# A change to a kernel

A Trainium2 kernel in raw Bass. Each change is traced through the code before it is run; then its result is given, and at the end why.

## The inputs

From the reference program:

~~~python
D_MODEL = 1024
BATCH = 1
SEQ = 256
DEPTH = 1
CHUNK = 64
N_ATTN_HEADS = 8
HEAD_DIM = 64
D_ATTN = N_ATTN_HEADS * HEAD_DIM
LEFT_CHUNKS = 8
BAND = (LEFT_CHUNKS + 1) * CHUNK
REL_MAX = 128
REL_MIN = -(CHUNK - 1)
N_REL = REL_MAX - REL_MIN + 1
D_CONV = D_MODEL - D_ATTN
CONV_WIDTH = 31
D_MIX = D_ATTN + D_CONV
D_IN_COLS = 3 * D_ATTN + 2 * D_CONV
N_EXPERTS = 32
TOP_K = 4
D_EXPERT = D_MODEL
SWIGLU_ALPHA = 1.702
SWIGLU_LIMIT = 7.0
RMS_EPS = 1e-5
LN_EPS = 1e-5
kernel_name = "hymba_conformer_chunkattn_moe_block"
_drawn_inputs = setup_inputs
def setup_inputs(seed: int = 0) -> dict:
    key = jax.random.key(seed)
    ks = jax.random.split(key, 20)
    f32 = jnp.float32
    L = DEPTH
    def nrm(k, shape, scale):
        return scale * jax.random.normal(k, shape, f32)
    return {
        "x": nrm(ks[0], (BATCH, SEQ, D_MODEL), 1.0),
        "norm_mix_g": 1.0 + nrm(ks[1], (L, D_MODEL), 0.02),
        "w_in": nrm(ks[2], (L, D_MODEL, D_IN_COLS), D_MODEL ** -0.5),
        "conv_dw_w": nrm(ks[3], (L, CONV_WIDTH, D_CONV), CONV_WIDTH ** -0.5),
        "conv_dw_b": nrm(ks[4], (L, D_CONV), 0.02),
        "conv_ln_g": 1.0 + nrm(ks[5], (L, D_CONV), 0.02),
        "conv_ln_b": nrm(ks[6], (L, D_CONV), 0.02),
        "rel_bias": nrm(ks[7], (L, N_ATTN_HEADS, N_REL), 0.1),
        "w_out": nrm(ks[8], (L, D_MIX, D_MODEL), D_MIX ** -0.5),
        "norm_ffn_g": 1.0 + nrm(ks[9], (L, D_MODEL), 0.02),
        "router_w": nrm(ks[10], (L, D_MODEL, N_EXPERTS), D_MODEL ** -0.5),
        "router_b": nrm(ks[11], (L, N_EXPERTS), 0.01),
        "exp_w_gate": nrm(ks[12], (L, N_EXPERTS, D_MODEL, D_EXPERT), D_MODEL ** -0.5),
        "exp_b_gate": nrm(ks[13], (L, N_EXPERTS, D_EXPERT), 0.02),
        "exp_w_up": nrm(ks[14], (L, N_EXPERTS, D_MODEL, D_EXPERT), D_MODEL ** -0.5),
        "exp_b_up": nrm(ks[15], (L, N_EXPERTS, D_EXPERT), 0.02),
        "exp_w_down": nrm(ks[16], (L, N_EXPERTS, D_EXPERT, D_MODEL), D_EXPERT ** -0.5),
        "exp_b_down": nrm(ks[17], (L, N_EXPERTS, D_MODEL), 0.02),
        "norm_final_g": 1.0 + nrm(ks[18], (D_MODEL,), 0.02),
    }
def setup_inputs(seed=0):
    import zlib
    import numpy as np
    out = dict(_drawn_inputs(seed))
    spreads = {}
    factors = {'exp_b_gate': 6.565, 'exp_b_up': 8.0, 'exp_b_down': 6.317, 'norm_final_g': 2.904}
    for name, (base, spread) in spreads.items():
        noise = np.random.default_rng([zlib.crc32(name.encode()), seed]).standard_normal(out[name].shape)
        drawn = base * np.exp(spread * noise) if base else spread * noise
        out[name] = __import__('jax').numpy.asarray(drawn.astype(out[name].dtype))
    for name, factor in factors.items():
        out[name] = (out[name] * factor).astype(out[name].dtype)
    return out
~~~

## The kernel

This version passes the check below. Parts that the changes do not touch are left out, as marked.

~~~python
from contextlib import ExitStack
import concourse.bass as bass
from concourse import mybir
P = 128
F32 = mybir.dt.float32
I32 = mybir.dt.int32
U32 = mybir.dt.uint32
ALU = mybir.AluOpType
ACT = mybir.ActivationFunctionType
AX = mybir.AxisListType
D = 1024
T = 256
KT = D // P
TT = T // P
HEADS, HD = 8, 64
D_ATTN = HEADS * HD
D_CONV = 512
CC = D_CONV // P
TAPS = 31
PAD = TAPS - 1
E = 32
TOPK = 4
CAP = 64
EXTRA = T // CAP - 1
PAIRS = E // 2
LIMIT = 7.0
ALPHA = 1.702
PIECES = 4
PK = KT // PIECES
WARM_UP = 8
HEAD_START = 10
EPS = 1e-5
MASKED = -1e30
HB = 512
class Steps:
    def __init__(self, eng, sem):
        self.eng, self.sem, self.n = eng, sem, 0
    def mark(self, ins):
        ins.then_inc(self.sem, 1)
        self.n += 1
        return self.n
    def wait(self, n=None):
        self.eng.wait_ge(self.sem, self.n if n is None else n)
def build_block(nc, a, out):
    with ExitStack() as ctx:
        def sb(name, shape, dt=F32):
            return ctx.enter_context(nc.sbuf_tensor(name, shape, dt))
        def psum(name, shape):
            return ctx.enter_context(nc.psum_tensor(name, shape, F32))
        def sem(name):
            return ctx.enter_context(nc.semaphore(name))
        y = psum("y", [P, 2 * TT, HB])
        b4, b5, b6, b7 = (psum(f"b{i}", [P, HB]) for i in range(4, 8))
        bank = [b4, b5, b6, b7]
        hb = [b5, b6]
        slot = sb("slot", [P, 5, KT, D])
        GATE, UP, DOWN = (0, 3), (1, 4), 2
        work = sb("work", [P, 6392])
        h2 = sb("h2", [P, TT, D])
# ... lines 60 to 64 left out
        ident = ident_w[:]
        ones = sb("ones", [P, P])
        before = sb("before", [P, P])
        iota = sb("iota", [P, T + 1])
        bias_gu = sb("bias_gu", [P, HB])
        rank = sb("rank", [P, TT, E])
        share = sb("share", [P, TT, E])
# ... lines 72 to 74 left out
        def part(t, at, shape):
            n = 1
            for s in shape:
                n *= s
            v = t[:, at:at + n]
            if len(shape) == 1:
                return v
            names = "abc"[:len(shape)]
            return v.rearrange(f"p ({' '.join(names)}) -> p {' '.join(names)}",
                               **{c: s for c, s in zip(names[1:], shape[1:])})
        xg = part(work, 0, [KT, 2 * CAP])
# ... lines 86 to 90 left out
        sel = part(work, 4216, [TT, 2 * CAP])
        wsel = part(work, 4472, [TT, 3 * CAP])
        wselT = part(work, 4856, [2, T])
# ... lines 94 to 106 left out
        junk = [h2[:, 1, 0:HB], h2[:, 1, HB:D], probsT[:].rearrange("p h k -> p (h k)")[:, 0:HB],
                part(work, 4216, [HB])]
        sgate = part(h2f, 1024, [CC, T])
        lnrow = part(h2f, 1024, [CC, T])
        probs = part(late, 0, [2, 3 * P])
        sumsq = part(late, 0, [T])
        lgT = part(work, 2048, [T])
        lg = part(work, 2304, [TT, E])
        hit = part(work, 2368, [TT * TOPK, E])
        whit = part(work, 2624, [TT * TOPK, E])
        mask = part(work, 2880, [TT, E])
        mask3 = part(work, 2048, [TT, EXTRA * E])
        w_conv = slot[:, 4].rearrange("p a b -> p (a b)").rearrange("p (c k n) -> p c k n", c=CC, k=KT)
        w_qk = slot[:, 3].rearrange("p a b -> p (a b)").rearrange("p (c k n) -> p c k n", c=4, k=KT)
        w_out = slot[:, 4]
        s2 = slot[:, 2].rearrange("p a b -> p (a b)")
        w_v = s2[:, 0:4096].rearrange("p (k n) -> p k n", k=KT)
        qkT = s2[:, 4096:6144].rearrange("p (c w t) -> p c w t", c=4, w=2)
        relb = s2[:, 6144:8192].rearrange("p (h k) -> p h k", h=HEADS)
        wselT_more = part(slot[:, 3, 0], 0, [2, T])
        yg_more = part(slot[:, 3, 1], 0, [2, HB])
        outb = slot[:, 0].rearrange("p a b -> p (a b)")[:, 0:TT * D].rearrange("p (t d) -> p t d", t=TT)
        g_mix = cols[:, 0:KT]
        dw = cols[:, KT:KT + CC * TAPS].rearrange("p (c k) -> p c k", c=CC)
        c0 = KT + CC * TAPS
# ... lines 132 to 136 left out
        topw = sm[:, 36:44].rearrange("p (t k) -> p t k", t=TT)
        topi = sb("topi", [P, TT, 8], U32)
        topf = sm[:, 44:52].rearrange("p (t k) -> p t k", t=TT)
        wsum = sm[:, 52:54]
        rstd_col = sm[:, 59:61]
        dummy = sm[0:1, 61:63]
        code_e, code_c, thresh, flag, place = (sm[:, 54 + i:55 + i] for i in range(5))
        onehot = part(work, 2048 + TT * EXTRA * E, [EXTRA * E])
        d_cols, d_qk, d_v, d_wout, d_rel, d_small, d_gffn, d_bias, d_yg, d_gfin, d_out = (
            sem(f"d_{n}") for n in ("cols", "qk", "v", "wout", "rel", "small", "gffn",
                                    "bias", "yg", "gfin", "out"))
        d_xT = [sem(f"d_xT{h}") for h in range(2)]
        d_conv = [sem(f"d_conv{c}") for c in range(CC + 1)]
        d_slot = [[sem(f"d_slot{s}{q}") for q in range(PIECES)] for s in range(5)]
        ident_ready, const_ready, cleared = sem("ident_ready"), sem("const_ready"), sem("cleared")
        norm_ready, col_mm, col_ready, gate_in, seed_mm, relb_ready, sumsq_ready, lgt_read, gained, rms_ready = (
            sem(n) for n in ("norm_ready", "col_mm", "col_ready", "gate_in", "seed_mm", "relb_ready", "sumsq_ready", "lgt_read", "gained",
                              "rms_ready"))
        pool_step, dve_step, act_step = sem("pool_step"), sem("dve_step"), sem("act_step")
        dve_tail, dve_over = sem("dve_tail"), sem("dve_over")
        sq_ready, ssum_done, var_ready, sd_ready = (sem(n) for n in ("sq_ready", "ssum_done", "var_ready", "sd_ready"))
        hT_ready, conv_mm, sgate_ready, conv_read = (sem(n) for n in ("hT_ready", "conv_mm", "sgate_ready", "conv_read"))
        qk_mm, qk_ready, v_mm, v_ready = (sem(n) for n in ("qk_mm", "qk_ready", "v_mm", "v_ready"))
        acc_ready, mu_mm, cent_ready, lnsq_ready, lnv_mm, lnv_ready, lnsd_ready, xn_ready, lnsig_ready, conv_ready = (
            sem(n) for n in ("acc_ready", "mu_mm", "cent_ready", "lnsq_ready", "lnv_mm", "lnv_ready",
                             "lnsd_ready", "xn_ready", "lnsig_ready", "conv_ready"))
        score_mm, score_read, max_ready, exp_ready, rden_ready, probs_ready, probsT_mm, probsT_ready, av_mm, av_ready = (
            sem(n) for n in ("score_mm", "score_read", "max_ready", "exp_ready", "rden_ready", "probs_ready", "probsT_mm",
                             "probsT_ready", "av_mm", "av_ready"))
        out_mm, ssq_ready, ms_ready, rms_sd, h2_ready, h2T_mm, h2T_act, h2T_dve, lg_mm, lgT_ready, lgt_mm = (
            sem(n) for n in ("out_mm", "ssq_ready", "ms_ready", "rms_sd", "h2_ready", "h2T_mm", "h2T_act",
                             "h2T_dve", "lg_mm", "lgT_ready", "lgt_mm"))
        top_shift, top_exp, mask_ready, rank_mm, cnt_mm, flag_ready, place_mm, onehot_ready, list_mm, meta_ready = (
            sem(n) for n in ("top_shift", "top_exp", "mask_ready", "rank_mm", "cnt_mm", "flag_ready",
                             "place_mm", "onehot_ready", "list_mm", "meta_ready"))
        gate_mm, up_mm, hidT_mm, down_mm, gath_mm, wselT_mm, fin_mm = (
            sem(n) for n in ("gate_mm", "up_mm", "hidT_mm", "down_mm", "gath_mm", "wselT_mm", "fin_mm"))
        gate_ready, up_ready, part_ready, hid_ready, pick_ready, sel_ready, wsel_ready, xg_ready = (
            sem(n) for n in ("gate_ready", "up_ready", "part_ready", "hid_ready", "pick_ready", "sel_ready",
                             "wsel_ready", "xg_ready"))
        sig_ready, hidT_ready, wselT_ready, yg_ready = (
            sem(n) for n in ("sig_ready", "hidT_ready", "wselT_ready", "yg_ready"))
# ... lines 179 to 184 left out
        N_LIST = EXTRA * E
        def more_passes(eng, body):
            eng.wait_ge(meta_ready, 1)
            count = eng.value_load(meta[0:1, 2 * N_LIST:2 * N_LIST + 1], min_val=0, max_val=N_LIST)
            with eng.If(count > 0):
                with eng.Fori(0, count) as m:
                    body(m)
            return count
        def expert_of(eng, m):
            return eng.value_load(meta[0:1, bass.ds(m, 1)], min_val=0, max_val=E - 1)
        def place_of(eng, m):
            return eng.value_load(meta[0:1, bass.ds(m + N_LIST, 1)], min_val=CAP, max_val=CAP * EXTRA)
# ... lines 197 to 200 left out
            def load(kind, e, s, pieces=range(PIECES), wait=None):
                src = a[kind][bass.ds(e, 1)].rearrange("o (k p) n -> p (o k) n", p=P)
                for q in pieces:
                    if wait:
                        sp.wait_ge(wait[0], wait[1] + q)
                    k = slice(q * PK, (q + 1) * PK)
                    sp.dma_start(slot[:, s, k], src[:, k]).then_inc(d_slot[s][q], 16)
# ... lines 208 to 239 left out
            def next_gate(n, j):
                load("w_gate", n + 2, GATE[j], wait=(gate_mm, n * PIECES + 1))
            def next_up(n, j):
                load("w_up", n + 2, UP[j], wait=(up_mm, n * PIECES + 1))
            def next_down(n):
                load("w_down", n + 1, DOWN, wait=(down_mm, n * PIECES + 1))
# ... lines 246 to 261 left out
            def weights_again(m):
                e = expert_of(sp, m)
                sp.wait_ge(down_mm, PIECES * E)
                sp.wait_ge(o_scat, m + 1)
                for k, kind in enumerate(("w_gate", "w_up", "w_down")):
                    src = a[kind][bass.ds(e, 1)].rearrange("o (k p) n -> p (o k) n", p=P)
                    sp.dma_start(slot[:, k], src).then_inc(o_slot[k], 16)
# ... lines 269 to 279 left out
            def one(ins):
                st.mark(ins)
                st.wait()
# ... lines 283 to 305 left out
        def _(act):
            s = nc.scalar
            def table(func, n):
                s.activation(dummy[:, 1:2], dummy[:, 0:1], func).then_inc(act_step, 1)
                act.wait_ge(act_step, n)
# ... lines 311 to 324 left out
            def exps(h):
                p, q = h % 2, 2 * (h % 2)
                act.wait_ge(max_ready, h + 1)
                s.activation(probs[:, p, 0:T], probs[:, p, 0:T], ACT.Exp, bias=negmax[:, q:q + 1],
                             accum_out=den[:, q:q + 1])
                s.activation(probs[:, p, T:3 * P], probs[:, p, T:3 * P], ACT.Exp, bias=negmax[:, q + 1:q + 2],
                             accum_out=den[:, q + 1:q + 2]).then_inc(exp_ready, 1)
            def normalise(h):
                p, q = h % 2, 2 * (h % 2)
                act.wait_ge(exp_ready, h + 1)
                act.wait_ge(rden_ready, h + 1)
                s.activation(probs[:, p, 0:T], probs[:, p, 0:T], ACT.Copy, scale=rden[:, q:q + 1])
                s.activation(probs[:, p, T:3 * P], probs[:, p, T:3 * P], ACT.Copy,
                             scale=rden[:, q + 1:q + 2]).then_inc(probs_ready, 1)
            def probs_T_out(c):
                for h in (2 * c, 2 * c + 1):
                    act.wait_ge(probsT_mm, h + 1)
                    s.activation(probsT[:, h % 2], hb[h % 2][:, 0:3 * P], ACT.Copy).then_inc(probsT_ready, 1)
            def values_out(c):
                act.wait_ge(av_mm, c + 1)
                s.activation(mixT[:, c], b7[:, (c % 2) * T:(c % 2 + 1) * T], ACT.Copy).then_inc(av_ready, 1)
            for c in range(HEADS // 2):
                pair_of_heads = (2 * c, 2 * c + 1)
# ... lines 348 to 367 left out
            for t in range(TT):
                for h in range(2):
                    n = 2 * t + h
                    act.wait_ge(gained, n + 1)
                    s.activation(junk[n], y[:, n], ACT.Square,
                                 accum_out=ssq[:, n:n + 1]).then_inc(ssq_ready, 1)
                act.wait_ge(ms_ready, t + 1)
                s.activation(rstd[:, t:t + 1], rstd[:, t:t + 1], ACT.Sqrt).then_inc(rms_sd, 1)
                act.wait_ge(h2T_mm, 2 * t + 1)
                s.activation(hT[:, 0:4, t * P:(t + 1) * P], b4[:].rearrange("p (k n) -> p k n", k=4),
                             ACT.Copy).then_inc(h2T_act, 1)
                act.wait_ge(rms_ready, t + 1)
                act.wait_ge(h2T_mm, 2 * t + 2)
                s.activation(h2[:, t], h2[:, t], ACT.Copy, scale=rstd[:, t:t + 1]).then_inc(h2_ready, 1)
            table(ACT.Exp, 5)
            act.wait_ge(top_shift, TT)
            s.activation(topw, topw, ACT.Exp).then_inc(top_exp, 1)
            table(ACT.Sigmoid, 6)
            act.wait_ge(wselT_mm, 1)
            s.activation(wselT.rearrange("p o t -> p (o t)"), b5[:], ACT.Copy).then_inc(wselT_ready, 1)
            def gate_and_hidden(n):
                act.wait_ge(gate_ready, n + 1)
                s.activation(sig, gate, ACT.Sigmoid, scale=ALPHA).then_inc(sig_ready, 1)
                act.wait_ge(hidT_mm, n + 1)
                s.activation(hidT.rearrange("p a b -> p (a b)"), b5[:], ACT.Copy).then_inc(hidT_ready, 1)
            def weights_T(n, src):
                act.wait_ge(wselT_mm, n)
                s.activation(wselT.rearrange("p o t -> p (o t)"), src, ACT.Copy).then_inc(wselT_ready, 1)
            with act.Fori(0, PAIRS - 1) as i:
                for j in range(2):
                    gate_and_hidden(i * 2 + j)
                act.wait_ge(down_mm, (i + 1) * (2 * PIECES))
                s.activation(yg[:, 0], b6[:], ACT.Copy)
                s.activation(yg[:, 1], b7[:], ACT.Copy).then_inc(yg_ready, 1)
                weights_T(i + 2, b5[:])
            gate_and_hidden(E - 2)
            weights_T(PAIRS + 1, b6[:])
            gate_and_hidden(E - 1)
            act.wait_ge(down_mm, E * PIECES)
            s.activation(yg[:, 0], b6[:], ACT.Copy).then_inc(yg_ready, 1)
            def again(m):
                act.wait_ge(o_wselT_mm, m + 1)
                s.activation(wselT_more.rearrange("p o t -> p (o t)"), b7[:], ACT.Copy).then_inc(o_wselT, 1)
                act.wait_ge(o_gread, m + 1)
                s.activation(sig, gate, ACT.Sigmoid, scale=ALPHA).then_inc(o_sig, 1)
                act.wait_ge(o_hidT_mm, m + 1)
                s.activation(hidT.rearrange("p a b -> p (a b)"), b5[:], ACT.Copy).then_inc(o_hidT, 1)
                act.wait_ge(o_down, m + 1)
                s.activation(yg_more[0:CAP, 0], b6[0:CAP], ACT.Copy)
                s.activation(yg_more[CAP:P, 1], b7[CAP:P], ACT.Copy).then_inc(o_yg, 1)
            more_passes(act, again)
            table(ACT.Sqrt, 7)
# ... lines 420 to 428 left out
        def _(dve):
# ... lines 430 to 446 left out
            def conv_in(c):
                dve.wait_ge(conv_mm, c + 1)
                v.tensor_tensor(sgate[:, c], bank[c][:, T:2 * T], rstd_row, ALU.mult).then_inc(gate_in, 1)
                n = st.mark(v.tensor_tensor(padded[:, c, PAD:PAD + T], bank[c][:, 0:T], rstd_row, ALU.mult))
                st.wait(n)
            def conv_gate(c):
                dve.wait_ge(sgate_ready, c + 1)
                v.tensor_tensor(padded[:, c, PAD:PAD + T], padded[:, c, PAD:PAD + T], sgate[:, c],
                                ALU.mult).then_inc(conv_read, 1)
# ... lines 456 to 472 left out
            order += lanes[1][len(lanes[0]) - HEAD_START:]
            def taps(first, count):
                for c, k in order[first:first + count]:
                    tap(c, k)
                return first + count
            def qk_out(c):
                dve.wait_ge(qk_mm, c + 1)
                v.tensor_tensor(qkT[:, c], b4[:].rearrange("p (w t) -> p w t", w=2),
                                rstd_row.unsqueeze(1).to_broadcast([P, 2, T]), ALU.mult).then_inc(qk_ready, 1)
            def softmax_in(h):
                p, q = h % 2, 2 * (h % 2)
# ... lines 484 to 488 left out
                v.scalar_tensor_tensor(out=probs[:, p, T:3 * P], in0=hb[p][:, T:3 * P], scalar=HD ** -0.5,
                                       in1=relb[:, h, P:T], op0=ALU.mult, op1=ALU.add).then_inc(score_read, 1)
                dve.wait_ge(score_read, h + 1)
                v.tensor_reduce(negmax[:, q:q + 1], probs[:, p, 0:T], AX.X, ALU.max, negate=True)
                v.tensor_reduce(negmax[:, q + 1:q + 2], probs[:, p, T:3 * P], AX.X, ALU.max,
                                negate=True).then_inc(max_ready, 1)
            def softmax_sum(h):
                q = 2 * (h % 2)
                dve.wait_ge(exp_ready, h + 1)
                v.reciprocal(rden[:, q:q + 2], den[:, q:q + 2]).then_inc(rden_ready, 1)
            conv_in(0)
            n = 0
            conv_gate(0)
            dve.wait_ge(col_mm, 1)
            v.tensor_copy(rstd_col, b6[:, 0:2]).then_inc(col_ready, 1)
            for c, some in ((1, 9), (2, 13), (3, 13)):
                n = taps(n, some)
                conv_in(c)
                n = taps(n, 1)
                conv_gate(c)
            n = taps(n, 36)
            dve.wait_ge(relb_ready, 1)
            for c in range(HEADS // 2):
                qk_out(c)
                n = taps(n, 4)
                for h in (2 * c, 2 * c + 1):
                    softmax_in(h)
                n = taps(n, 5)
                for h in (2 * c, 2 * c + 1):
                    softmax_sum(h)
                n = taps(n, 6)
            dve.wait_ge(acc_ready, CC)
            dve.wait_ge(mu_mm, 1)
            for c in range(CC):
                v.scalar_tensor_tensor(out=acc[:, c], in0=b4[:, 0:T], scalar=-1.0 / D_CONV, in1=acc[:, c],
                                       op0=ALU.mult, op1=ALU.add).then_inc(cent_ready, 1)
            dve.wait_ge(lnv_mm, 1)
            v.tensor_scalar(lnrow[:, 0], b4[:, T:2 * T], 1.0 / D_CONV, EPS, ALU.mult, ALU.add).then_inc(lnv_ready, 1)
            dve.wait_ge(lnsd_ready, 1)
            st.mark(v.reciprocal(lnrow[:, 0], lnrow[:, 0]))
# ... lines 529 to 546 left out
            def times_gain(t):
                for h in range(2):
                    dve.wait_ge(out_mm, 2 * t + h + 1)
                    v.tensor_tensor(h2[:, t, h * HB:(h + 1) * HB], y[:, 2 * t + h], gain_ffn[:, h * HB:(h + 1) * HB],
                                    ALU.mult).then_inc(gained, 1)
            def second_rms(t):
                dve.wait_ge(ssq_ready, 2 * t + 2)
                st.mark(v.tensor_tensor(rstd[:, t:t + 1], ssq[:, 2 * t:2 * t + 1], ssq[:, 2 * t + 1:2 * t + 2], ALU.add))
                st.wait()
                v.tensor_scalar(rstd[:, t:t + 1], rstd[:, t:t + 1], 1.0 / D, EPS, ALU.mult,
                                ALU.add).then_inc(ms_ready, 1)
            def second_rms_inverse(t):
                dve.wait_ge(rms_sd, t + 1)
                v.reciprocal(rstd[:, t:t + 1], rstd[:, t:t + 1]).then_inc(rms_ready, 1)
            def h2T_out(t):
                dve.wait_ge(h2T_mm, 2 * t + 2)
                v.tensor_copy(hT[:, 4:8, t * P:(t + 1) * P],
                              b5[:].rearrange("p (k n) -> p k n", k=4)).then_inc(h2T_dve, 1)
            def logits_T(t):
                dve.wait_ge(lg_mm, t + 1)
                v.tensor_copy(lgT[:, t * P:(t + 1) * P], b6[:, t * P:(t + 1) * P]).then_inc(lgT_ready, 1)
            def top(t):
                dve.wait_ge(lgt_mm, t + 1)
                v.tensor_reduce(lg[:, t], b7[:, t * P:(t + 1) * P].rearrange("p (q e) -> p e q", q=4), AX.X,
                                ALU.add).then_inc(lgt_read, 1)
                dve.wait_ge(lgt_read, t + 1)
                dve.wait_ge(rms_ready, t + 1)
                st.mark(v.scalar_tensor_tensor(out=lg[:, t], in0=lg[:, t], scalar=rstd[:, t:t + 1], in1=router_b[:],
                                               op0=ALU.mult, op1=ALU.add))
# ... lines 576 to 582 left out
            def chosen(t, found):
                st.wait(found)
                st.mark(v.tensor_copy(topf[:, t], topi[:, t, 0:TOPK]))
                st.wait()
                st.mark(v.tensor_tensor(hit4[:, t], iota[:, 0:E].unsqueeze(1).to_broadcast([P, TOPK, E]),
                                        topf[:, t].unsqueeze(2).to_broadcast([P, TOPK, E]), ALU.is_equal))
                st.wait()
                v.tensor_reduce(mask[:, t], hit4[:, t].rearrange("p k e -> p e k"), AX.X, ALU.add).then_inc(mask_ready, 1)
            times_gain(0)
            second_rms(0)
            second_rms_inverse(0)
            h2T_out(0)
            times_gain(1)
            logits_T(0)
            second_rms(1)
            h2T_out(1)
            second_rms_inverse(1)
            found = top(0)
            logits_T(1)
            chosen(0, found)
            chosen(1, top(1))
            dve.wait_ge(mask_ready, TT)
            v.tensor_copy(mask3.rearrange("p t (c e) -> p t c e", c=EXTRA),
                          mask.unsqueeze(2).to_broadcast([P, TT, EXTRA, E])).then_inc(mask_ready, 1)
            dve.wait_ge(top_exp, 1)
            st.mark(v.tensor_reduce(wsum, topw, AX.X, ALU.add))
            st.wait()
            st.mark(v.reciprocal(wsum, wsum))
            st.wait()
            st.mark(v.tensor_tensor(topw, topw, wsum.unsqueeze(2).to_broadcast([P, TT, TOPK]), ALU.mult))
            st.wait()
            dve.wait_ge(rank_mm, 1)
            st.mark(v.scalar_tensor_tensor(out=rank[:, :, 0:E], in0=b6[:, T:T + TT * E].rearrange("p (t e) -> p t e", t=TT),
                                           scalar=1.0, in1=mask, op0=ALU.add, op1=ALU.mult))
            st.wait()
            def build_sel(e, places, width):
                k = width // CAP
                return v.tensor_tensor(
                    sel[:, :, 0:width].rearrange("p t (k c) -> p t k c", k=k),
                    places.unsqueeze(1).unsqueeze(1).to_broadcast([P, TT, k, CAP]),
                    rank[:, :, bass.ds(e, k)].unsqueeze(3).to_broadcast([P, TT, k, CAP]), ALU.is_equal)
            def build_wsel(e, k):
                v.tensor_tensor(wsel[:, :, 0:k * CAP].rearrange("p t (k c) -> p t k c", k=k),
                                sel[:, :, 0:k * CAP].rearrange("p t (k c) -> p t k c", k=k),
                                share[:, :, bass.ds(e, k)].unsqueeze(3).to_broadcast([P, TT, k, CAP]), ALU.mult)
                return v.tensor_tensor(wsel[:, :, 2 * CAP:3 * CAP], sel[:, :, 0:CAP],
                                       share[:, :, bass.ds(e, 1)].to_broadcast([P, TT, CAP]), ALU.mult)
            def build_pick(e, j):
                src = ident_w[:, bass.ds(e, 4, E)]
                return v.tensor_copy(pick[:, j], src.unsqueeze(2).to_broadcast([P, 4, CAP]))
            build_sel(0, iota[:, 1:CAP + 1], 2 * CAP).then_inc(sel_ready, 1)
            dve.wait_ge(cnt_mm, 1)
            v.tensor_scalar(flag[0:N_LIST], b7[0:N_LIST, 0:1], thresh[0:N_LIST], None, ALU.is_gt).then_inc(flag_ready, 1)
            st.mark(v.tensor_tensor(whit4, hit4, topw.unsqueeze(3).to_broadcast([P, TT, TOPK, E]), ALU.mult))
            st.wait()
            v.tensor_reduce(share[:, :, 0:E], whit4.rearrange("p t k e -> p t e k"), AX.X, ALU.add)
            st.mark(v.memset(wsel, 0.0))
            st.wait()
            v.tensor_copy(wsel[:, :, 0:E], share[:, :, 0:E])
            v.tensor_copy(wsel[:, :, 2 * CAP:2 * CAP + E], share[:, :, 0:E]).then_inc(wsel_ready, 1)
            dve.wait_ge(gath_mm, 1)
            v.tensor_copy(xg[:, 0:4].rearrange("p a b -> p (a b)"), b4[:]).then_inc(xg_ready, 1)
            for j in range(2):
                ins = build_pick(j, j)
            ins.then_inc(pick_ready, 1)
            dve.wait_ge(place_mm, 1)
            v.tensor_scalar(onehot[0:N_LIST], iota[0:N_LIST, 0:N_LIST], b7[0:N_LIST, 1:2], flag[0:N_LIST],
                            ALU.is_equal, ALU.mult).then_inc(onehot_ready, 1)
            dve.wait_ge(gath_mm, 2)
            v.tensor_copy(xg[:, 4:8].rearrange("p a b -> p (a b)"), b6[:]).then_inc(xg_ready, 1)
            dve.wait_ge(list_mm, 1)
            v.tensor_copy(meta[0:1, 0:2 * N_LIST + 1], b7[0:1, 8:8 + 2 * N_LIST + 1]).then_inc(meta_ready, 1)
            def hidden(n, meanwhile=None):
                dve.wait_ge(gate_mm, (n + 1) * PIECES)
                v.tensor_scalar(gate, b4[:], LIMIT, None, ALU.min).then_inc(gate_ready, 1)
                if meanwhile:
                    meanwhile()
                dve.wait_ge(sig_ready, n + 1)
                v.tensor_tensor(sig, gate, sig, ALU.mult).then_inc(part_ready, 1)
                dve.wait_ge(up_mm, (n + 1) * PIECES)
                v.tensor_scalar(up, b5[:], LIMIT, -LIMIT, ALU.min, ALU.max).then_inc(up_ready, 1)
                dve.wait_ge(part_ready, n + 1)
                dve.wait_ge(up_ready, n + 1)
                v.scalar_tensor_tensor(out=hid, in0=up, scalar=1.0, in1=sig, op0=ALU.add,
                                       op1=ALU.mult).then_inc(hid_ready, 1)
            def weights_of(i):
                dve.wait_ge(wselT_mm, i + 1)
                dve.wait_ge(sel_ready, i + 1)
                build_wsel(i * 2, 2).then_inc(wsel_ready, 1)
            with dve.Fori(0, PAIRS - 1) as i:
                weights_of(i)
                def next_sel():
                    dve.wait_ge(wsel_ready, i + 2)
                    build_sel(i * 2 + 2, iota[:, 1:CAP + 1], 2 * CAP).then_inc(sel_ready, 1)
                hidden(i * 2, next_sel)
                hidden(i * 2 + 1)
                for k in range(2):
                    dve.wait_ge(gath_mm, i * 2 + 3 + k)
                    v.tensor_copy(xg[:, 4 * k:4 * k + 4].rearrange("p a b -> p (a b)"), b4[:]).then_inc(xg_ready, 1)
                for j in range(2):
                    ins = build_pick(i * 2 + 2 + j, j)
# ... lines 684 to 687 left out
            dve.wait_ge(down_mm, E * PIECES)
            v.tensor_copy(yg[:, 1], b7[:]).then_inc(yg_ready, 1)
            def again(m):
                e = expert_of(dve, m)
                first = place_of(dve, m)
                dve.wait_ge(o_scat, m + 1)
                dve.wait_ge(pick_ready, PAIRS)
                build_sel(e, iota[:, bass.ds(first + 1, CAP)], CAP).then_inc(dve_over, 1)
                build_pick(e, 0)
                dve.wait_ge(dve_over, m + 1)
# ... lines 698 to 725 left out
        def _(pe):
            def mm(o, l, r, start, stop=False, **kw):
                return pe.matmul(o, l, r, start=start, stop=stop, skip_group_check=True, **kw)
            def seed(h):
                for k in range(4 * h, 4 * h + 4):
                    for t in range(TT):
                        last = pe.matmul(y[:, 2 * t + h, (k % 4) * P:(k % 4 + 1) * P], xT[:, k, t * P:(t + 1) * P],
                                         ident, start=k % 4 == 0, stop=k % 4 == 3, is_transpose=True,
                                         skip_group_check=True)
                return last
            def conv_proj(c, ks):
                for w in range(2):
                    for k in ks:
                        if c == 0 and w == 0:
                            pe.wait_ge(hT_ready, k + 1)
                        last = mm(bank[c][:, w * T:(w + 1) * T], w_conv[:, c, k, w * P:(w + 1) * P], hT[:, k],
                                  w == 0 and k == 0, w == 1 and k == KT - 1)
                return last
# ... lines 744 to 773 left out
            def qk_proj(c):
                for w in range(2):
                    for k in range(KT):
                        last = mm(b4[:, w * T:(w + 1) * T], w_qk[:, c, k, w * P:(w + 1) * P], hT[:, k],
                                  k == 0, k == KT - 1)
                last.then_inc(qk_mm, 1)
            def scores(h):
                c, lo, b = h // 2, (h % 2) * HD, hb[h % 2]
                r = slice(lo, lo + HD)
                mm(b[:, 0:T], qkT[r, c, 0, P:T], qkT[r, c, 1, 0:T], True, True)
                mm(b[:, T:3 * P], qkT[r, c, 0, 0:P], qkT[r, c, 1, 0:P], True, True).then_inc(score_mm, 1)
            def probs_T(h):
                pe.wait_ge(probs_ready, h + 1)
                for o, i in ((0, T), (P, 0), (T, P)):
                    last = pe.transpose(hb[h % 2][:, o:o + P], probs[:, h % 2, i:i + P], ident)
                last.then_inc(probsT_mm, 1)
            def weigh_values(c):
                at = (c % 2) * T
                for k in range(TT):
                    for p in range(2):
                        r, hd = slice(p * HD, p * HD + HD), (2 * c + p) * HD
                        last = mm(b7[r, at + k * P:at + T], val[:, k, hd:hd + HD],
                                  probsT[:, p, k * T:T + k * P], k == 0, k == 1)
                last.then_inc(av_mm, 1)
            def out_part(k, t, h):
                return mm(y[:, 2 * t + h], mixT[:, k, t * P:(t + 1) * P], w_out[:, k, h * HB:(h + 1) * HB], False,
                          k == 2 * CC - 1)
            def out_all(k):
                for t in range(TT):
                    for h in range(2):
                        out_part(k, t, h)
# ... lines 805 to 852 left out
            def h2_T(t):
                for k in range(KT):
                    if k % 4 == 0:
                        pe.wait_ge(gained, 2 * t + k // 4 + 1)
                    last = pe.transpose(bank[k // 4][:, (k % 4) * P:(k % 4 + 1) * P],
                                        h2[:, t, k * P:(k + 1) * P], ident)
                    if k % 4 == 3:
                        last.then_inc(h2T_mm, 1)
            def router(t):
                pe.wait_ge(h2T_act, t + 1)
                pe.wait_ge(h2T_dve, t + 1)
                pe.wait_ge(d_small, 32)
                for r in range(2):
                    for q in range(4):
                        k = 4 * r + q
                        last = mm(b6[32 * q:32 * q + 32, t * P:(t + 1) * P], router_w[:, k],
                                  hT[:, k, t * P:(t + 1) * P], r == 0, r == 1)
                last.then_inc(lg_mm, 1)
            def router_T(t):
                pe.wait_ge(lgT_ready, t + 1)
                if t >= 1:
                    pe.wait_ge(lgt_read, t)
                pe.transpose(b7[:, t * P:(t + 1) * P], lgT[:, t * P:(t + 1) * P], ident).then_inc(lgt_mm, 1)
# ... lines 876 to 898 left out
            def gather(k, o, width):
                n = HB // width
                for kk in range(n):
                    for t in range(TT):
                        f = (k + kk) * P
                        last = mm(o[:, kk * width:(kk + 1) * width], h2[:, t, f:f + P], sel[:, t, 0:width],
                                  t == 0, t == TT - 1)
                return last
            def weigh_T(o):
                for order in range(2):
                    for t in range(TT):
                        at = (order * TT + t) * P
                        last = pe.transpose(o[:, at:at + P], wsel[:, t, order * CAP:order * CAP + P], ident)
                return last
            def k_tiles(w, waits, count, product, pieces=PIECES):
                for k in range(KT):
                    for wait in waits.get(k, ()):
                        pe.wait_ge(*wait)
                    last = product(k, w[:, k])
                    if (k + 1) % (KT // pieces) == 0:
                        last.then_inc(count, 1)
            def project(o, lhs, w, waits, bias, j, count, pieces=PIECES):
                for h in range(2):
                    mm(o[h * CAP:(h + 1) * CAP, :], pick[:, j, bias + h], bias_gu[:], True)
                def product(k, wk):
                    for h in range(2):
                        last = mm(o[h * CAP:(h + 1) * CAP, :], lhs(k), wk[:, h * HB:(h + 1) * HB], False, k == KT - 1)
                    return last
                k_tiles(w, waits, count, product, pieces)
            def down(outs, w, waits, j, count, pieces=PIECES):
                def product(k, wk):
                    for h in range(2):
                        q = h ^ j
                        last = mm(outs[h][q * CAP:(q + 1) * CAP, :],
                                  hidT[:, k % 4, (k // 4) * CAP:(k // 4 + 1) * CAP],
                                  wk[:, h * HB:(h + 1) * HB], k == 0, k == KT - 1)
                    return last
                k_tiles(w, waits, count, product, pieces)
            def hid_T(o):
                for c in range(4):
                    last = pe.transpose(o[:, c * P:(c + 1) * P], hid[:, c * P:(c + 1) * P], ident)
                return last
            def scatter(h, ts, weights=wselT, rows=slice(0, P), outputs=yg):
                for t in ts:
                    last = mm(y[:, 2 * t + h], weights[rows, h, t * P:(t + 1) * P], outputs[rows, h], False)
                return last
            pe.wait_ge(h2_ready, TT)
            pe.wait_ge(sel_ready, 1)
            gather(0, b4, 2 * CAP).then_inc(gath_mm, 1)
            pe.wait_ge(flag_ready, 1)
            mm(b7[0:N_LIST, 1:2], before[0:N_LIST, 0:N_LIST], flag[0:N_LIST], True, True).then_inc(place_mm, 1)
            gather(4, b6, 2 * CAP).then_inc(gath_mm, 1)
            pe.wait_ge(onehot_ready, 1)
            mm(b7[0:1, 8:8 + N_LIST], code_e[0:N_LIST], onehot[0:N_LIST], True, True)
            mm(b7[0:1, 8 + N_LIST:8 + 2 * N_LIST], code_c[0:N_LIST], onehot[0:N_LIST], True, True)
            mm(b7[0:1, 8 + 2 * N_LIST:9 + 2 * N_LIST], flag[0:N_LIST], ones[0:N_LIST, 0:1], True,
               True).then_inc(list_mm, 1)
            pe.wait_ge(wsel_ready, 1)
            weigh_T(b5).then_inc(wselT_mm, 1)
            pe.wait_ge(d_bias, 16)
            def loaded(sl, count):
                return {q * PK: [(d_slot[sl][q], count * 16)] for q in range(PIECES)}
            def gate_up(i, j, between=()):
                def tokens(k):
                    return xg[:, k, j * CAP:(j + 1) * CAP]
                waits = loaded(GATE[j], i + 1)
                if j == 0:
                    pe.wait_ge(pick_ready, i + 1)
                    pe.wait_ge(xg_ready, i * 2 + 1)
                    waits[KT // 2].append((xg_ready, i * 2 + 2))
                project(b4, tokens, slot[:, GATE[j]], waits, 0, j, gate_mm)
                for wait in between:
                    pe.wait_ge(*wait)
                project(b5, tokens, slot[:, UP[j]], loaded(UP[j], i + 1), 2, j, up_mm)
            with pe.Fori(0, PAIRS - 1) as i:
                gate_up(i, 0, [(wselT_ready, i + 1)])
                pe.wait_ge(d_yg, 32)
                scatter(0, range(TT))
                pe.wait_ge(hid_ready, i * 2 + 1)
                hid_T(b5).then_inc(hidT_mm, 1)
                scatter(1, range(TT))
                pe.wait_ge(hidT_ready, i * 2 + 1)
# ... lines 981 to 984 left out
                pe.wait_ge(gate_ready, i * 2 + 2)
                gather(0, b4, 2 * CAP).then_inc(gath_mm, 1)
                pe.wait_ge(hid_ready, i * 2 + 2)
                hid_T(b5).then_inc(hidT_mm, 1)
                pe.wait_ge(xg_ready, i * 2 + 3)
                gather(4, b4, 2 * CAP).then_inc(gath_mm, 1)
                pe.wait_ge(hidT_ready, i * 2 + 2)
                down((b6, b7), slot[:, DOWN], loaded(DOWN, i * 2 + 2), 1, down_mm)
                pe.wait_ge(wsel_ready, i + 2)
                weigh_T(b5).then_inc(wselT_mm, 1)
            gate_up(PAIRS - 1, 0, [(wselT_ready, PAIRS)])
            scatter(0, range(TT))
            pe.wait_ge(hid_ready, E - 1)
            hid_T(b5).then_inc(hidT_mm, 1)
            scatter(1, range(TT)).then_inc(o_scat, 1)
            pe.wait_ge(wsel_ready, PAIRS + 1)
            weigh_T(b6).then_inc(wselT_mm, 1)
            gate_up(PAIRS - 1, 1, [(hidT_ready, E - 1)])
            pe.wait_ge(wselT_ready, PAIRS + 1)
            down((b6, b7), slot[:, DOWN], loaded(DOWN, E - 1), 0, down_mm)
            pe.wait_ge(hid_ready, E)
            hid_T(b5).then_inc(hidT_mm, 1)
            pe.wait_ge(hidT_ready, E)
            down((b6, b7), slot[:, GATE[0]], loaded(GATE[0], PAIRS + 1), 1, down_mm)
# ... lines 1009 to 1032 left out
_SHAPES = ["xT", "cols", "w_conv", "w_qk", "w_v", "relb", "w_out", "gain_ffn", "router_w", "router_b", "bias_gu",
# ... lines 1034 to 1037 left out
    def columns(v):
        return v.reshape(-1, P).T
    def rows(v):
        return np.ascontiguousarray(np.broadcast_to(v, (P, v.shape[-1])))
    w = w_in[0].reshape(KT, P, -1).transpose(1, 0, 2)
    q, k, v, conv, gate = (w[:, :, i * HB:(i + 1) * HB] for i in range(5))
    def pairs(l, r):
        return np.ascontiguousarray(np.stack(
            [np.concatenate([l[:, :, c * P:(c + 1) * P], r[:, :, c * P:(c + 1) * P]], axis=2) for c in range(4)]))
# ... lines 1047 to 1049 left out
    taps = conv_dw_w[0].T.reshape(CC, P, TAPS).transpose(1, 0, 2).reshape(P, CC * TAPS)
# ... lines 1051 to 1061 left out
def kernel(**inputs):
# ... lines 1063 to 1068 left out
    for name in _SHAPES:
        v = np.ascontiguousarray(laid[name])
        arrays[f"in_{name}"] = v
        args[name] = nc.dram_tensor(f"in_{name}", v.shape, mybir.dt.from_np(v.dtype), kind="ExternalInput").ap()
    out = nc.dram_tensor("out_y", (T, D), F32, kind="ExternalOutput").ap()
# ... lines 1074 to 1077 left out
~~~

## The check

Each version is built for the chip and then run in the instruction-level simulator with its race detector on. The run must end, and the outputs must be finite and agree with the reference within bounds. A version can fail by a data race, a semaphore race, a deadlock, NaN or inf, wrong values, a read of memory that it has not written, or a refusal by the build. The simulator fills memory that was never written with NaN and refuses most reads of bytes that still belong to an earlier tile.

## Change 1, to the kernel above

~~~diff
--- before.py
+++ after.py
@@ -116,6 +116,7 @@
         whit = part(work, 2624, [TT * TOPK, E])
         mask = part(work, 2880, [TT, E])
         mask3 = part(work, 2048, [TT, EXTRA * E])
+        xtok = part(work, 1024, [D])
         w_conv = slot[:, 4].rearrange("p a b -> p (a b)").rearrange("p (c k n) -> p c k n", c=CC, k=KT)
         w_qk = slot[:, 3].rearrange("p a b -> p (a b)").rearrange("p (c k n) -> p c k n", c=4, k=KT)
         w_out = slot[:, 4]
@@ -149,9 +150,9 @@
         d_conv = [sem(f"d_conv{c}") for c in range(CC + 1)]
         d_slot = [[sem(f"d_slot{s}{q}") for q in range(PIECES)] for s in range(5)]
         ident_ready, const_ready, cleared = sem("ident_ready"), sem("const_ready"), sem("cleared")
-        norm_ready, col_mm, col_ready, gate_in, seed_mm, relb_ready, sumsq_ready, lgt_read, gained, rms_ready = (
+        norm_ready, col_mm, col_ready, gate_in, seed_mm, relb_ready, sumsq_ready, lgt_read, gained, rms_ready, xtok_dve, xtok_act, xtokT_mm = (
             sem(n) for n in ("norm_ready", "col_mm", "col_ready", "gate_in", "seed_mm", "relb_ready", "sumsq_ready", "lgt_read", "gained",
-                              "rms_ready"))
+                              "rms_ready", "xtok_dve", "xtok_act", "xtokT_mm"))
         pool_step, dve_step, act_step = sem("pool_step"), sem("dve_step"), sem("act_step")
         dve_tail, dve_over = sem("dve_tail"), sem("dve_over")
         sq_ready, ssum_done, var_ready, sd_ready = (sem(n) for n in ("sq_ready", "ssum_done", "var_ready", "sd_ready"))
@@ -383,8 +384,10 @@
             act.wait_ge(top_shift, TT)
             s.activation(topw, topw, ACT.Exp).then_inc(top_exp, 1)
             table(ACT.Sigmoid, 6)
+            act.wait_ge(gath_mm, 2)
+            s.activation(xtok[:, HB:D], b6[:], ACT.Copy).then_inc(xtok_act, 1)
             act.wait_ge(wselT_mm, 1)
-            s.activation(wselT.rearrange("p o t -> p (o t)"), b5[:], ACT.Copy).then_inc(wselT_ready, 1)
+            s.activation(wselT.rearrange("p o t -> p (o t)"), b6[:], ACT.Copy).then_inc(wselT_ready, 1)
             def gate_and_hidden(n):
                 act.wait_ge(gate_ready, n + 1)
                 s.activation(sig, gate, ACT.Sigmoid, scale=ALPHA).then_inc(sig_ready, 1)
@@ -506,7 +509,7 @@
                 conv_in(c)
                 n = taps(n, 1)
                 conv_gate(c)
-            n = taps(n, 36)
+            n = taps(n, 34)
             dve.wait_ge(relb_ready, 1)
             for c in range(HEADS // 2):
                 qk_out(c)
@@ -604,13 +607,6 @@
             dve.wait_ge(mask_ready, TT)
             v.tensor_copy(mask3.rearrange("p t (c e) -> p t c e", c=EXTRA),
                           mask.unsqueeze(2).to_broadcast([P, TT, EXTRA, E])).then_inc(mask_ready, 1)
-            dve.wait_ge(top_exp, 1)
-            st.mark(v.tensor_reduce(wsum, topw, AX.X, ALU.add))
-            st.wait()
-            st.mark(v.reciprocal(wsum, wsum))
-            st.wait()
-            st.mark(v.tensor_tensor(topw, topw, wsum.unsqueeze(2).to_broadcast([P, TT, TOPK]), ALU.mult))
-            st.wait()
             dve.wait_ge(rank_mm, 1)
             st.mark(v.scalar_tensor_tensor(out=rank[:, :, 0:E], in0=b6[:, T:T + TT * E].rearrange("p (t e) -> p t e", t=TT),
                                            scalar=1.0, in1=mask, op0=ALU.add, op1=ALU.mult))
@@ -633,23 +629,31 @@
             build_sel(0, iota[:, 1:CAP + 1], 2 * CAP).then_inc(sel_ready, 1)
             dve.wait_ge(cnt_mm, 1)
             v.tensor_scalar(flag[0:N_LIST], b7[0:N_LIST, 0:1], thresh[0:N_LIST], None, ALU.is_gt).then_inc(flag_ready, 1)
+            dve.wait_ge(top_exp, 1)
+            st.mark(v.tensor_reduce(wsum, topw, AX.X, ALU.add))
+            st.wait()
+            st.mark(v.reciprocal(wsum, wsum))
+            st.wait()
+            st.mark(v.tensor_tensor(topw, topw, wsum.unsqueeze(2).to_broadcast([P, TT, TOPK]), ALU.mult))
+            st.wait()
             st.mark(v.tensor_tensor(whit4, hit4, topw.unsqueeze(3).to_broadcast([P, TT, TOPK, E]), ALU.mult))
             st.wait()
-            v.tensor_reduce(share[:, :, 0:E], whit4.rearrange("p t k e -> p t e k"), AX.X, ALU.add)
+            st.mark(v.tensor_reduce(share[:, :, 0:E], whit4.rearrange("p t k e -> p t e k"), AX.X, ALU.add))
+            dve.wait_ge(place_mm, 1)
+            v.tensor_scalar(onehot[0:N_LIST], iota[0:N_LIST, 0:N_LIST], b7[0:N_LIST, 1:2], flag[0:N_LIST],
+                            ALU.is_equal, ALU.mult).then_inc(onehot_ready, 1)
+            dve.wait_ge(gath_mm, 1)
+            v.tensor_copy(xtok[:, 0:HB], b4[:]).then_inc(xtok_dve, 1)
             st.mark(v.memset(wsel, 0.0))
             st.wait()
             v.tensor_copy(wsel[:, :, 0:E], share[:, :, 0:E])
             v.tensor_copy(wsel[:, :, 2 * CAP:2 * CAP + E], share[:, :, 0:E]).then_inc(wsel_ready, 1)
-            dve.wait_ge(gath_mm, 1)
-            v.tensor_copy(xg[:, 0:4].rearrange("p a b -> p (a b)"), b4[:]).then_inc(xg_ready, 1)
             for j in range(2):
                 ins = build_pick(j, j)
             ins.then_inc(pick_ready, 1)
-            dve.wait_ge(place_mm, 1)
-            v.tensor_scalar(onehot[0:N_LIST], iota[0:N_LIST, 0:N_LIST], b7[0:N_LIST, 1:2], flag[0:N_LIST],
-                            ALU.is_equal, ALU.mult).then_inc(onehot_ready, 1)
-            dve.wait_ge(gath_mm, 2)
-            v.tensor_copy(xg[:, 4:8].rearrange("p a b -> p (a b)"), b6[:]).then_inc(xg_ready, 1)
+            for k, o in enumerate((b5, b4)):
+                dve.wait_ge(xtokT_mm, k + 1)
+                v.tensor_copy(xg[:, 4 * k:4 * k + 4].rearrange("p a b -> p (a b)"), o[:]).then_inc(xg_ready, 1)
             dve.wait_ge(list_mm, 1)
             v.tensor_copy(meta[0:1, 0:2 * N_LIST + 1], b7[0:1, 8:8 + 2 * N_LIST + 1]).then_inc(meta_ready, 1)
             def hidden(n, meanwhile=None):
@@ -944,17 +948,25 @@
                 return last
             pe.wait_ge(h2_ready, TT)
             pe.wait_ge(sel_ready, 1)
-            gather(0, b4, 2 * CAP).then_inc(gath_mm, 1)
-            pe.wait_ge(flag_ready, 1)
-            mm(b7[0:N_LIST, 1:2], before[0:N_LIST, 0:N_LIST], flag[0:N_LIST], True, True).then_inc(place_mm, 1)
-            gather(4, b6, 2 * CAP).then_inc(gath_mm, 1)
+            for h in range(2):
+                for t in range(TT):
+                    last = mm(bank[2 * h][:], sel[:, t], h2[:, t, h * HB:(h + 1) * HB], t == 0, t == TT - 1)
+                last.then_inc(gath_mm, 1)
+                if h == 0:
+                    pe.wait_ge(flag_ready, 1)
+                    mm(b7[0:N_LIST, 1:2], before[0:N_LIST, 0:N_LIST], flag[0:N_LIST], True, True).then_inc(place_mm, 1)
             pe.wait_ge(onehot_ready, 1)
             mm(b7[0:1, 8:8 + N_LIST], code_e[0:N_LIST], onehot[0:N_LIST], True, True)
             mm(b7[0:1, 8 + N_LIST:8 + 2 * N_LIST], code_c[0:N_LIST], onehot[0:N_LIST], True, True)
             mm(b7[0:1, 8 + 2 * N_LIST:9 + 2 * N_LIST], flag[0:N_LIST], ones[0:N_LIST, 0:1], True,
                True).then_inc(list_mm, 1)
+            for h, o in enumerate((b5, b4)):
+                pe.wait_ge((xtok_dve, xtok_act)[h], 1)
+                for k in range(4):
+                    last = pe.transpose(o[:, k * P:(k + 1) * P], xtok[:, (4 * h + k) * P:(4 * h + k + 1) * P], ident)
+                last.then_inc(xtokT_mm, 1)
             pe.wait_ge(wsel_ready, 1)
-            weigh_T(b5).then_inc(wselT_mm, 1)
+            weigh_T(b6).then_inc(wselT_mm, 1)
             pe.wait_ge(d_bias, 16)
             def loaded(sl, count):
                 return {q * PK: [(d_slot[sl][q], count * 16)] for q in range(PIECES)}
@@ -964,7 +976,7 @@
                 waits = loaded(GATE[j], i + 1)
                 if j == 0:
                     pe.wait_ge(pick_ready, i + 1)
-                    pe.wait_ge(xg_ready, i * 2 + 1)
+                    waits[0].append((xg_ready, i * 2 + 1))
                     waits[KT // 2].append((xg_ready, i * 2 + 2))
                 project(b4, tokens, slot[:, GATE[j]], waits, 0, j, gate_mm)
                 for wait in between:
~~~

### Trace

1. The diff, in order.
   - `xtok = part(work, 1024, [D])`: work columns 1024 to 2047.
   - Three new semaphores: `xtok_dve`, `xtok_act`, `xtokT_mm`.
   - ACT: new copy `b6` -> `xtok[:, HB:D]` after `gath_mm` 2. The first `wselT` copy now reads `b6`, not `b5`.
   - DVE: `taps(n, 36)` becomes 34. The `topw` normalisation moves below `flag`. `share` is now marked. `onehot` moves up. New copy `b4` -> `xtok[:, 0:HB]`. The `xg` copies move after `build_pick` and read `b5`, then `b4`, on `xtokT_mm` 1 and 2.
   - PE: the first gather becomes `sel` stationary and `h2` moving into `b4` and `b6`. Eight transposes of `xtok` go into `b5` and `b4`. The first `weigh_T` goes into `b6`.
   - PE `gate_up`: the standalone wait `xg_ready, i * 2 + 1` moves into `waits[0]`.

2. Shapes and values of the new gather. `sel[:, t]` is [128 tokens, 128 slots] and `h2[:, t, h*HB:(h+1)*HB]` is [128 tokens, 512], so the output is [128 slots, 512], one full bank. A transpose of block `4*h + k` gives [features, slots], which is what `xg[:, 4h+k]` held before. h=0 goes to `b5` and `xg[:, 0:4]`; h=1 goes to `b4` and `xg[:, 4:8]`. The pairing on both engines is `(b5, b4)`. The values match, provided the banks are safe.

3. Is `xtok` free? `xg` occupies 0..1023, `lgT` starts at 2048, and `onehot` runs from 2048+192=2240 to 2335. The owners of 1024..2047 stand in lines left out, so the place of `pick` relative to `xtok` is unseen. Nothing printed shows an overlap. The halves are written before their reads: `pe.wait_ge((xtok_dve, xtok_act)[h], 1)`.

4. Does `taps(n, 34)` drop work? The counts sum to 38+34+4*15=132, against 134 before. There are at most CC*TAPS=124 (c, k) pairs, and slicing past the end is harmless. Under that reading of `order`, none is lost.

5. Moved DVE arithmetic. `topw` is read next by `whit4`, and the `top_exp` wait moves with the block. `rank` needs `mask`, not `topw`. `flag` needs `cnt_mm`, which does not hang on `topw`. `share` is marked, then the `memset` is marked, and `st.wait()` covers both before `wsel` is filled from `share`. `onehot` waits `place_mm` 1 and reads `b7` column 1; the next PE writes to `b7` follow `pe.wait_ge(onehot_ready, 1)`. This part is ordered.

6. Is there a cycle? DVE signals `flag_ready`, PE runs `place_mm` and the second `gath_mm`, DVE signals `onehot_ready` and `xtok_dve`, and ACT signals `xtok_act` after `gath_mm` 2 and `table(ACT.Sigmoid, 6)`. PE then transposes to `xtokT_mm` 2. DVE reaches `wsel_ready` and `pick_ready` without needing the transposes. `top_exp` precedes ACT's new wait. No circular wait appears.

7. Banks one by one, starting with `b6`. The h=1 product into `b6` follows the `flag_ready` wait, and DVE's `rank` read of `b6` is waited on before `build_sel` and `flag`. ACT's read of `b6` ends with `xtok_act`, which PE waits for at h=1 before `weigh_T(b6)`. ACT's `wselT` read of `b6` is signalled by `wselT_ready` 1, waited through `between` before the second projection, hence before `down` writes `b6`. Closed.

8. Bank `b5`. Transposes into `b5` come after the router phase, whose `pe.wait_ge(h2T_dve, t + 1)` covers the old DVE read. DVE copies `b5` to `xg` with `xg_ready` 1. The first later write to `b5` is `project(b5, ...)`, after a `gate_up` product at k=4 that waited `xg_ready` 2. Closed.

9. Bank `b4`, first use. The product h=0 fills it, DVE reads it into `xtok[:, 0:HB]` and increments `xtok_dve`. PE waits `xtok_dve` 1 before any transpose, so the h=1 transposes into `b4` follow that read.

10. Bank `b4`, second use. Its reader is DVE's `k=1` copy after `xtokT_mm` 2, signalled by the second increment of `xg_ready`. What does PE wait for before it writes `b4` next? Its list after the transposes: `wsel_ready` 1, `weigh_T(b6)`, `d_bias` 16, then in `gate_up(0, 0)` `pe.wait_ge(pick_ready, 1)`. Then `project(b4, ...)` issues at once `mm(o[h * CAP:(h + 1) * CAP, :], pick[:, j, bias + h], bias_gu[:], True)` over all 128 partitions and 512 columns of `b4`. On DVE, `wsel_ready` and `pick_ready` are both incremented before the loop `for k, o in enumerate((b5, b4))`. None of PE's waits implies that the copy from `b4` has run.

11. Does the wait moved to `waits[0]` help? It sits in `k_tiles`, after the two bias matmuls, and its value at i=0 is `xg_ready` 1, which only says that `b5` was copied. Products k=0 to 3 also write `b4` before k=4 asks `xg_ready` 2. So even in its old place, that wait would not protect `b4` now; formerly the second half lived in `b6`. `d_bias` and `d_slot` are DMA completions and say nothing about this DVE copy.

12. Could hardware order rescue this? PE and DVE are separate instruction streams. The Trainium skill's PSUM page says two engines must not touch one bank and quadrant together and asks for a semaphore guard by bank; a collision gives an error or wrong reads. Here the bytes are identical as well: the bias and gate sums would overwrite transposed tokens.

13. Middle and last trips. For i=1 the `b4` copies after `gath_mm` 3 and 4 both come before the calls `build_pick(i * 2 + 2 + j, j)`; the increment of `pick_ready` is in lines left out. If it follows them, `pick_ready` 2 covers both copies, and i=7 and the final `gate_up(PAIRS - 1, 0)` behave alike. The fault belongs to i=0, where pick is built before the copies.

14. Weighing. The unordered pair is PE's bias matmuls into `b4` against DVE's `tensor_copy(xg[:, 4:8], b4)`. It lacks an edge on every schedule, and it is met before any output is compared. Wrong values could follow but would come later; the unseen layout is a lesser risk. The forecast is a data race on PSUM bank `b4` at the start of the first expert.

Verdict before the run: it fails with a data race (chance of passing: 4 in 100).

### Result

The version failed with a data race.

~~~text
PsumBankConflict: PSUM bank conflict (core 0): DVE READ(b4) and the earlier PE WRITE(b4) both use PSUM bank 4, partitions 0-31, and nothing orders them: the earlier instruction is PE instruction #327 and engine DVE is only synchronized with PE instructions through #322.
Prior Instruction I-1753 :  PE Matmult wait:S[pick_ready]>=R[PE_tmp_1750] out=[dt.float32@b4_set:[[512, 64], [1, 512]]] in=[dt.float32@bias_gu_set:[[512, 128], [1, 512]], dt.float32@work_set+5368:[[6392, 128], [1, 64]]] start_tensor_calc=True stop_tensor_calc=False tile_size=(128, 64) tile_position=(0, 0) 
Current Instruction I-1131 : DVE TensorCopy wait:S[xtokT_mm]>=2 out=[dt.float32@work_set+512:[[6392, 128], [1, 512]]] in=[dt.float32@b4_set:[[512, 128], [1, 512]]]  update:S[xg_ready]++1
~~~

## Trying a fix

Step 10 found this fault. I-1753 is the first bias matmul into b4, waiting only on pick_ready; I-1131 is the DVE copy that waits xtokT_mm 2. A repair can hold PE for xg_ready 2 before the loop; later trips reuse b4 behind pick_ready, likely incremented after their copies.

~~~diff
--- before.py
+++ after.py
@@ -969,4 +969,5 @@
             weigh_T(b6).then_inc(wselT_mm, 1)
             pe.wait_ge(d_bias, 16)
+            pe.wait_ge(xg_ready, 2)
             def loaded(sl, count):
                 return {q * PK: [(d_slot[sl][q], count * 16)] for q in range(PIECES)}
~~~

The second increment of xg_ready comes from the copy out of b4, so every later PE write to b4 follows it. DVE reaches that copy on xtokT_mm 2, which PE signals before the new wait, and needs nothing later from PE; no cycle forms. The remaining risk is the left-out layout: another owner of work columns 1024 to 2047, perhaps a DMA target, could conflict with xtok. The first run got past the writes of xtok, which makes this less likely. Chance of passing: 88 in 100.

The patched version passed the check.

The pass confirms that `pe.wait_ge(xg_ready, 2)` closes the reported pair and that no second fault shows in this check; the patched version was not run on a chip. It cures the fault. It gives up no safe overlap: at the first trip the bias matmuls and products k=0 to 3 write `b4`, so they have to wait for the copy out of `b4` in any case. Alternatively, `build_pick` with its increment could follow the copy loop. The later-trip remark in the cause guesses at left-out lines.

## Why change 1 failed

The deciding rule is in the message and in the Trainium skill's PSUM page: two engines on one bank and quadrant must be ordered. The edge has to precede the first write to the bank.

In the passing kernel `b4` held the first half only, and `pe.wait_ge(xg_ready, i * 2 + 1)` stood before `project`; the second half lay in `b6`. The same page says that where the two accesses meet in time a chip raises an error and the reader mostly gets wrong data; here the data could be overwritten too.

The trace in hindsight. Step 10 decided it, and step 11 rightly showed that `xg_ready` 1, moved or not, could not protect `b4`. The counts of step 4 hold: 38+34+60=132 against 134, with at most 124 pairs. Step 3 rested on the left-out layout of `pick`; the message puts the pick operand at `work_set+5368`, outside 1024 to 2047, and the patched version keeps `xtok` there, so that doubt is settled for this check. Step 13 rested on an unseen `pick_ready` increment; the patched version keeps the moved wait, and its new wait counts only to 2, so its later trips still depend on that increment, and its pass bears the step out for this check. What the overwriting of step 12 does to the outputs was not seen.

To carry over. When a PSUM bank gains a second use, check that the next engine to write the bank is ordered after the last read, before its first write such as a bias matmul, and not merely before its later products.
